# Two-layer modulated transformer with differential attention, retention, MLP and PEER routing

A Trainium2 kernel in Tile, and a series of changes to it. Each change is traced through the code, then its result is given.

The kernel keeps the 256 tokens as two tiles of 128 in `net.X` and streams weights through `slab`, which loads a `raw` tile and splits it into a rounded high part and a remainder. `mm3` then multiplies with three matmuls into one PSUM tile; `acc` and `wk` hand out such tiles, four slots each. `start` and `first_attention` do the first layer's projections and attention, `second_mixer` does the second layer's mixers, and `Keys` and `Peer` score and route the experts. Background generators in `net.bg`, advanced by `tick`, compute the modulation vectors that `start` does not, between slabs. The framework derives the waits for data dependencies from the traced reads and writes of tiles, while `issue_after` and `in_order` add only scheduling edges.

## The inputs

The reference program's inputs, by name, type and shape:

~~~text
x: float32 [1, 256, 1024]
c: float32 [1, 1024]
ctx: float32 [1, 256, 1024]
c_ctx: float32 [1024]
ada_w: float32 [2, 1024, 6144]
ada_b: float32 [2, 6144]
attn_w_in: float32 [1, 1024, 2304]
attn_w_out: float32 [1, 1024, 1024]
diff_lambda: float32 [1, 4, 64]
diff_subln_g: float32 [1, 128]
q_norm_g: float32 [1, 64]
k_norm_g: float32 [1, 64]
conv_w_in: float32 [1, 1024, 3072]
conv_w: float32 [1, 3, 1024]
conv_b: float32 [1, 1024]
conv_w_out: float32 [1, 1024, 1024]
mlp_w1: float32 [2, 1024, 4096]
mlp_w2: float32 [2, 4096, 1024]
ln_g: float32 [2, 2, 1024]
ln_b: float32 [2, 2, 1024]
mix_norm_g_2: float32 [1, 1024]
w_in_2: float32 [1, 1024, 6656]
ret_w_branch_2: float32 [1, 1024, 1024]
moba_q_gain_2: float32 [1, 64]
moba_k_gain_2: float32 [1, 64]
moba_w_branch_2: float32 [1, 512, 1024]
rel_bias_2: float32 [32, 8]
w_out_2: float32 [1, 1024, 1024]
ffn_norm_g_2: float32 [1, 1024]
peer_w_q_2: float32 [1, 1024, 2048]
peer_sub_keys_2: float32 [1, 8, 2, 128, 128]
peer_u_2: float32 [1, 16384, 1024]
peer_v_2: float32 [1, 16384, 1024]
~~~

## The kernel

This version passes the check below. Parts that the changes do not touch are left out, as marked.

~~~python
import math
from contextlib import ExitStack, contextmanager, nullcontext
import numpy as np
import concourse.bass as bass
import concourse.tile as tile
from concourse import mybir
F32 = mybir.dt.float32
F32R = mybir.dt.float32r
BF16 = mybir.dt.bfloat16
I32 = mybir.dt.int32
U32 = mybir.dt.uint32
AF = mybir.ActivationFunctionType
OP = mybir.AluOpType
AX = mybir.AxisListType
PSUM = bass.MemoryType.PSUM
DRAM = bass.MemoryType.DRAM
D = 1024
KD = 8
S = 256
NT = 2
HID = 4096
ALPHA = float(4 ** 0.25)
EPS = 1e-6
NEG = -1e30
GRID_W = 64
LAM_INIT = 0.8 - 0.6 * math.exp(0.0)
RECT = ((0, 1, 16), (1, 2, 8), (2, 4, 5), (4, 8, 3), (8, 16, 1))
NCAND = sum((b - a) * w for a, b, w in RECT)
TL = 384
RES = 2
ALAG = 2
LEAD = 2
EARLY = 45
SPARE = 1.6
RATE = 5
HOT, LAG = 8, 4
PE = mybir.EngineType.PE
ORDERED = (mybir.EngineType.Activation, mybir.EngineType.DVE, mybir.EngineType.Pool, PE)
KEYS = ((1, 0), (0, 1), (2, 0), (3, 0), (1, 1), (2, 1), (3, 1))
# ... lines 40 to 75 left out
class Net:
    def __init__(self, tc, ins, out, dbg):
        self.tc, self.nc, self.i, self.out, self.dbg = tc, tc.nc, ins, out, dbg
        self.bg = []
        self.n, self.pace, self.credit = 0, 1.2, 0.0
        self.normed = None
        self.mod, self.gate, self.loose = {}, {}, set()
    def name(self, p):
        self.n += 1
        return f"{p}{self.n}"
    def dump(self, key, ap):
        if self.dbg and key in self.dbg:
            self.nc.sync.dma_start(self.dbg[key], ap)
    def tick(self):
        self.credit += self.pace
        while self.credit >= 1.0:
            self.credit -= 1.0
            if self.bg and next(self.bg[0], 0) is None:
                self.bg.pop(0)
    def finish(self, g):
        for _ in g:
            pass
        if g in self.bg:
            self.bg.remove(g)
    def mm3(self, ps, a, b, ak, bk, start, stop):
        nc = self.nc
        nc.tensor.matmul(ps, ak(a[0]), bk(b[0]), start=start, stop=False, skip_group_check=True)
        nc.tensor.matmul(ps, ak(a[0]), bk(b[1]), start=False, stop=False, skip_group_check=True)
        self.last = nc.tensor.matmul(ps, ak(a[1]), bk(b[0]), start=False, stop=stop, skip_group_check=True)
    def slab(self, src, k0, c0, w=512, pool=None, early=False):
        nc = self.nc
        if not early:
            self.tick()
        raw = self.raw.tile([128, 2, 512], F32, name="raw")
        nc.sync.dma_start(raw[:, :, :w], src[k0 * 128:(k0 + 2) * 128, c0:c0 + w].rearrange("(k p) n -> p k n", p=128))
        pool = pool or self.wsp
        hi = pool.tile([128, 2, 512], F32R, name="whi")
        lo = pool.tile([128, 2, 512], F32R, name="wlo")
        after = None if early else self.normed
        with self.tc.issue_after(after.ins) if after else nullcontext():
            self.high = nc.scalar.activation(hi[:, :, :w], raw[:, :, :w], AF.Copy)
        self.low = nc.vector.tensor_tensor(lo[:, :, :w], raw[:, :, :w], hi[:, :, :w].bitcast(F32), op=OP.subtract)
        return hi, lo
    def split(self, full, hi, lo):
        self.rounded = self.nc.scalar.activation(hi, full, AF.Copy)
        return self.nc.vector.tensor_tensor(lo, full, hi.bitcast(F32), op=OP.subtract)
    def acc(self):
        return self.ps.tile([128, 512], F32, name="acc", bufs=4)
    def wk(self):
        return self.ps.tile([128, 512], F32, name="wk", bufs=4)
    def rsqrt(self, x, n):
        nc = self.nc
        p = self.sm
        t = p.tile([128, 16], I32, name="rs_i")
        y = p.tile([128, 16], F32, name="rs_y", bufs=8)
        z = p.tile([128, 16], F32, name="rs_z")
# ... lines 132 to 138 left out
    def rsqrt_of_sum(self, ss):
        nc = self.nc
        v = self.sm.tile([128, 1], F32, name="rv_v")
        nc.vector.tensor_scalar(v, ss, -4.0 / D, -4.0 * EPS, op0=OP.mult, op1=OP.add)
        y = self.sm.tile([128, 1], F32, name="rv_y")
        z = self.sm.tile([128, 1], F32, name="rv_z")
        q = self.sm.tile([128, 1], F32, name="rv_q")
# ... lines 146 to 148 left out
        o = self.sm.tile([128, 1], F32, name="rv_o", bufs=6)
        nc.vector.scalar_tensor_tensor(o, z, 3.0, y, op0=OP.add, op1=OP.mult)
        return o
    def rms(self, src):
        nc = self.nc
        j = self.wd.tile([128, D], BF16, name="junk", bufs=1)
        ss = self.sm.tile([128, 1], F32, name="rms_s")
        nc.scalar.activation(j, src, AF.Square, accum_out=ss)
        return self.rsqrt_of_sum(ss)
    def transpose_in(self, src, t, hT, A=None, B=None, kd=KD):
        nc = self.nc
        sl = slice(t * 128, (t + 1) * 128)
        for g in range(kd // 4):
            ks = slice(g * 4, g * 4 + 4)
            pair = isinstance(hT, tuple)
            full = self.wd.tile([128, 4, 128], F32, name="full", bufs=3) if pair else hT[:, ks, sl]
# ... lines 165 to 185 left out
    def hT(self):
        return tuple(self.hp.tile([128, KD, S], F32R, name="hT", bufs=4) for _ in range(2))
    def x8(self, shape, dt=F32):
        return self.xp.tile(shape, dt, name="x8", bufs=3)
    def bcast(self, src, off, n=D, name="gb", pool=None, bufs=2):
        g = (pool or self.wd).tile([128, n], F32, name=name, bufs=bufs)
        self.nc.gpsimd.dma_start(g, bass.AP(tensor=src.tensor, offset=src.offset + off, ap=[[0, 128], [1, n]]))
        return g
    def lin_T(self, src, c0, n, acts, k=KD, skew=(), last=None, early=()):
        for c in range(0, n, 512):
            w = min(512, n - c)
            slabs = {}
            for p0 in range(0, len(acts), 2):
                pair = acts[p0:p0 + 2]
                ps = [self.acc() for _ in pair]
                for k0 in range(0, k, 2):
                    if k0 not in slabs:
                        slabs[k0] = self.slab(src, k0, c0 + c, w, last if c + 512 >= n else None, c // 512 in early)
                order = [(k0, x) for k0 in range(0, k, 2) for x in range(len(pair))]
                if c // 512 in skew:
                    order.sort(key=lambda o: o[1])
                for k0, x in order:
                    h, t = pair[x]
                    s = slice(t * 128, (t + 1) * 128)
                    for m in range(2):
                        kk = k0 + m
                        self.mm3(ps[x][:, :w], h, slabs[k0], lambda a: a[:, kk, s], lambda b: b[:, m, :w],
                                 kk == 0, kk == k - 1)
                    if k0 + 2 == k:
                        yield (h, t), c // 512, ps[x]
# ... lines 216 to 227 left out
    def lin_F(self, hT, src, c0, first=False):
        if first:
            for (h, t), c, ps in self.lin_T(src, c0, 512, [(hT, 0), (hT, 1)], skew=(0,), early=(0,)):
                o = self.wd.tile([128, 512], F32, name="mr", bufs=2)
# ... lines 232 to 248 left out
    def ada_sums(self, l, g):
        nc = self.nc
        w, ab = self.i["ada_w"][l], self.i["ada_b"]
        self.mod[l, g] = t = self.cp.tile([128, 2, 8], F32, name=f"m{l}{g}")
        raw, stage, acc = {}, [], None
        def product(f, acc):
# ... lines 255 to 263 left out
            b = self.adp.tile([128, 512], F32, name="adab", bufs=1)[:, :256]
# ... lines 265 to 269 left out
            def gate():
                nc.vector.tensor_tensor(b, p[:, :256], b, op=OP.add)
                self.gate[l, g] = gt = self.dr.tile([D], F32, name=f"gate{l}{g}")
                for j in range(4):
                    nc.gpsimd.dma_start(gt[j * 256:(j + 1) * 256], b[32 * j:32 * j + 1, :])
            return gate
        for n in range(2 * KD + 3):
# ... lines 277 to 284 left out
            if n < 2 * KD:
                f, k = divmod(n, KD)
                raw[n] = self.adp.tile([128, 1024], F32, name="adaw", bufs=3)
# ... lines 288 to 302 left out
    def ada_products(self, l, g):
        nc = self.nc
        ps = self.wk()
        w = self.i["ada_w"][l]
        b = self.adp.tile([128, 512], F32, name="adab", bufs=1)
        ab = self.i["ada_b"]
        nc.gpsimd.memset(b, 0.0)
        for j in range(4):
            nc.gpsimd.dma_start(b[32 * j:32 * j + 1, :],
                                bass.AP(tensor=ab.tensor, offset=ab.offset + l * 6144 + g * 2048 + j * 512,
                                        ap=[[512, 1], [1, 512]]))
        raw = {}
        for n in range(2 * KD + 1):
            if n < 2 * KD:
                k, f = divmod(n, 2)
                raw[n] = self.adp.tile([128, 1024], F32, name="adaw", bufs=3)
                nc.sync.dma_start(raw[n].rearrange("p (j c) -> p j c", j=4),
                                  w[k * 128:(k + 1) * 128, g * 2048:(g + 1) * 2048].rearrange(
                                      "p (j f c) -> p f j c", j=4, f=2)[:, f])
            if n > 0:
                k, f = divmod(n - 1, 2)
                with self.tc.issue_after(self.last.ins):
                    for j in range(4):
                        x = nc.tensor.matmul(ps[32 * j:32 * j + 32, f * 256:(f + 1) * 256], self.cT[:, k, :],
                                             raw[n - 1][:, j * 256:(j + 1) * 256], start=(n == 1), stop=(k == KD - 1),
                                             tile_position=(0, 32 * j), skip_group_check=True)
                        self.loose.add(x.ins.name)
            if n < 2 * KD:
                yield 1
        nc.vector.tensor_tensor(b, ps, b, op=OP.add)
        self.mod[l, g] = self.ada_fm(b, f"m{l}{g}")
        if g:
            gt = self.dr.tile([D], F32, name=f"gate{l}{g}")
            for j in range(2):
                r = 32 * (j if g == 1 else 2 + j)
                nc.gpsimd.dma_start(gt[j * 512:(j + 1) * 512], b[r:r + 1, :])
            self.gate[l, g] = gt
        yield None
    def ada_fm(self, rows, name):
# ... lines 342 to 345 left out
        t = self.cp.tile([128, 2, 8], F32, name=name)
# ... lines 347 to 349 left out
    def add_norm(self, t, ps, gate):
        nc = self.nc
        r = self.wd.tile([128, D], F32, name="resid", bufs=RES)
        sm = self.sm.tile([128, 2], F32, name="ln_s")
# ... lines 354 to 358 left out
        nm = self.sm.tile([128, 1], F32, name="ln_m")
        nc.vector.scalar_tensor_tensor(nm, sm[:, 0:1], sm[:, 1:2], self.rD, op0=OP.add, op1=OP.mult)
        j = self.wd.tile([128, D], BF16, name="junk", bufs=1)
        ss = self.sm.tile([128, 1], F32, name="ln_q")
# ... lines 363 to 366 left out
    def affine_x(self, t, r, g, b):
        nc = self.nc
        nc.vector.tensor_tensor(self.X[:, t, :], r, g, op=OP.mult)
        nc.vector.tensor_tensor(self.X[:, t, :], self.X[:, t, :], b, op=OP.add)
    def affine_fm(self, gcol, bcol, sc, sh, name):
        nc = self.nc
        A = self.cp.tile([128, 8], F32, name=name + "A")
        B = self.cp.tile([128, 8], F32, name=name + "B")
        nc.vector.scalar_tensor_tensor(A, sc, 1.0, gcol, op0=OP.add, op1=OP.mult)
        nc.vector.scalar_tensor_tensor(B, sc, 1.0, bcol, op0=OP.add, op1=OP.mult)
        nc.vector.tensor_tensor(B, B, sh, op=OP.add)
        return A, B
    def mlp(self, l, hT, done, vectors):
# ... lines 380 to 382 left out
        def up(j):
            hid = self.x8([128, 2, 4, S], F32R)
            hids[j] = (hid[:, 0], hid[:, 1])
            for bs, ts, ps in self.lin_F(hT, w1, j * 512, first=(j == 0)):
                r = self.wd.tile([128, 512], F32, name="mr", bufs=2).rearrange("p (n t) -> p n t", n=ps.shape[1])
# ... lines 388 to 409 left out
        with self.tc.tile_pool(name=f"wx{l}", bufs=4, reuse_waits="tile") as wx:
            up(0)
            for j in range(8):
# ... lines 413 to 416 left out
                down(j, wx)
def staggered(n, first, second, lag):
    held = {}
    for k in range(n + lag):
        if k < n:
            held[k] = first(k)
        if k >= lag:
            second(k - lag, held.pop(k - lag))
def rope_apply(net, z, nh, cosT, sinT, dst, halfview, rstd=None):
    nc = net.nc
    n = nh * 64
    t1 = net.wa.tile([128, 512], F32, name="rp1", bufs=1)
    t2 = net.wa.tile([128, 512], F32, name="rp2", bufs=1)
# ... lines 430 to 448 left out
def head_rms(net, z, nh, scale=None):
    nc = net.nc
    n = nh * 64
    j = net.wa.tile([128, 512], F32, name="rp1", bufs=1)
    nc.scalar.activation(j[:, :n], z, AF.Square, scale=1.0 if scale is None else scale)
    ss = net.sm.tile([128, 8], F32, name="hss")
# ... lines 455 to 459 left out
    return r
def trans4(net, src, dst, n=4, vector=False):
    nc = net.nc
    p = net.wk()
    for k in range(n):
        nc.tensor.transpose(p[:, k * 128:(k + 1) * 128], src[:, k * 128:(k + 1) * 128], net.ident)
    p = p[:, :n * 128].rearrange("p (k t) -> p k t", k=n)
    if vector:
        nc.vector.tensor_copy(dst, p)
    else:
        nc.scalar.activation(dst, p, AF.Copy)
def softmax_rows(net, sc, e):
    nc = net.nc
    m = net.sm.tile([128, 1], F32, name="smx")
    nc.vector.tensor_reduce(m, sc, axis=AX.X, op=OP.max, negate=True)
    ss = net.sm.tile([128, 1], F32, name="sms")
    net.exp = nc.scalar.activation(e, sc, AF.Exp, bias=m, accum_out=ss)
    r = net.sm.tile([128, 1], F32, name="smr")
    nc.vector.reciprocal(r, ss)
    return r
def start(net, hL, hC):
    nc, tc, i = net.nc, net.tc, net.i
    w = i["attn_w_in"][0]
    m00 = net.cp.tile([128, 2, KD, 2], F32, name="m00")
    acts = [(hC, 0), (hC, 1), (hL, 0), (hL, 1)]
    ps = [net.acc() for _ in acts]
    with tc.tile_pool(name="start", bufs=1, reuse_waits="tile") as st:
        bias = st.tile([128, 2, KD], F32, name="bias")
        nc.sync.dma_start(bias, i["k_b00"])
        sel = st.tile([128, 2], F32, name="sel")
        nc.sync.dma_start(sel, i["k_sel"])
        f = {m: net.x8([128, KD, S]) for m in (1, 0)}
        sl, block, half, mod = {}, {}, {}, {}
        def modulation(k):
            if k % 2 == 0 and k:
                sl[k] = sl[k + 1] = net.slab(w, k, 512)
            a = st.tile([128, KD, 2, 128], F32, name="a00", bufs=3)
            nc.sync.dma_start(a, i["k_a00"][k])
            if k % 2 == 0:
                for m, nm in ((1, "k_ctxT"), (0, "k_xT")):
                    nc.sync.dma_start(f[m][:, k:k + 2, :], i[nm][:, k:k + 2, :])
            if k == 0:
                sl[k] = sl[k + 1] = net.slab(w, k, 512)
            p = net.wk()
            for kk in range(KD):
                j = 32 * (kk % 4)
                block[k] = nc.tensor.matmul(p[j:j + 32, 0:256], net.cT[:, kk, :], a[:, kk].rearrange("p s n -> p (s n)"),
                                 start=(kk < 4), stop=(kk >= 4), tile_position=(0, j), skip_group_check=True)
            r = st.tile([128, 2, 128], F32, name="r00", bufs=2)
            nc.scalar.activation(r.rearrange("p s n -> p (s n)"), p[:, 0:256], AF.Copy)
            p = net.wk()
            if k:
                products(k - 1, (0, 1))
            for s in range(2):
                with tc.issue_after(half[k - 1].ins) if k else nullcontext():
                    mod[k] = nc.tensor.matmul(p[:, 2 * s:2 * s + 2], r[:, s, :], sel, start=True, stop=True)
            nc.vector.tensor_scalar(m00[:, 0, k, :], p[:, 0:2], bias[:, 0, k:k + 1], None, op0=OP.add)
            nc.vector.tensor_scalar(m00[:, 1, k, :], p[:, 2:4], bias[:, 1, k:k + 1], 1.0, op0=OP.add, op1=OP.add)
            for m, h in ((1, hC), (0, hL)):
                x = f[m][:, k, :]
                nc.vector.tensor_scalar(x, x, m00[:, 1, k, m:m + 1], m00[:, 0, k, m:m + 1], op0=OP.mult, op1=OP.add)
                net.first_done = net.split(x, h[0][:, k, :], h[1][:, k, :])
        def products(k, js):
            for j in js:
                h, t = acts[j]
                s = slice(t * 128, (t + 1) * 128)
                with tc.issue_after((block[k + 1] if j < 2 else mod[k + 1]).ins) if k < KD - 1 else nullcontext():
                    net.mm3(ps[j], h, sl[k], lambda q: q[:, k, s], lambda b: b[:, k % 2, :], k == 0, k == KD - 1)
                if j == 1:
                    half[k] = net.last
        for k in range(KD):
            modulation(k)
            if k:
                products(k - 1, (2, 3))
        products(KD - 1, range(4))
    return list(zip(acts, ps))
def first_attention(net, hL, hC, kps):
    nc, tc, i = net.nc, net.tc, net.i
    w = i["attn_w_in"][0]
    with tc.tile_pool(name="at", bufs=1, reuse_waits="tile") as ap:
        net.wa = ap
        qA = net.wd.tile([128, 4, S], F32, name="gb", bufs=2)
        kA = net.x8([128, 4, 512])
        qB = net.wd.tile([128, 4, S], F32, name="gb", bufs=2)
        kB = ap.tile([128, 2, 512], F32, name="kB")
        vA = net.x8([128, 4, 512])
        vB = ap.tile([128, 4, 128], F32, name="vB")
# ... lines 547 to 549 left out
        lv = ap.tile([128, 4, 64], F32, name="lv")
        nc.gpsimd.dma_start(lv, bass.AP(tensor=i["diff_lambda"].tensor, offset=i["diff_lambda"].offset,
                                        ap=[[0, 128], [64, 4], [1, 64]]))
        gt = ap.tile([128, NT, 6, 64], F32, name="gt")
# ... lines 554 to 556 left out
        for t in range(NT):
            for a, g in ((0, gq), (2, gk)):
                nc.gpsimd.tensor_tensor(gt[:, t, a, :], net.tabs[:, t, 0, :], g, op=OP.mult)
                for u in range(2):
                    sv = net.tabs[:, t, 1, :].rearrange("p (a u w) -> p a u w", a=2, u=2)[:, :, u, :]
                    gv = g.rearrange("p (a u w) -> p a u w", a=2, u=2)[:, :, 1 - u, :]
                    dv = gt[:, t, a + 1, :].rearrange("p (a u w) -> p a u w", a=2, u=2)[:, :, u, :]
                    nc.gpsimd.tensor_tensor(dv, sv, gv, op=OP.mult)
        lat = [(hL, 0), (hL, 1)]
        ctx = [(hC, 0), (hC, 1)]
        def key_tile(h, t):
            return (2 if h is hL else 0) + t
        def qk_chunk(acts, dstq):
            for (h, t), ps in acts:
                o = net.wa.tile([128, 512], F32, name="qk_o", bufs=2)
                if h is hL:
                    rope_apply(net, ps, 8, *((net.tabs[:, t, 0, :], net.tabs[:, t, 1, :]) if dstq is kA else
                                        (gt[:, t, 4, :], gt[:, t, 5, :])), o, (2, 16))
                else:
                    nc.scalar.activation(o, ps, AF.Copy)
                kt = key_tile(h, t) if dstq is kA else t
                trans4(net, o, dstq[:, :, kt * 128:(kt + 1) * 128])
        qk_chunk(kps, kA)
        qk_chunk(((a, ps) for a, c, ps in net.lin_T(w, 0, 512, lat)), qA)
        nc.gpsimd.tensor_scalar(gs, gs, 1.0 - LAM_INIT, 0.0, op0=OP.mult, op1=OP.add)
        lj = ap.tile([128, 64], F32, name="lj")
        ls = ap.tile([128, 2], F32, name="ls")
        with tc.issue_after(net.low.ins):
            for a in range(2):
                nc.vector.scalar_tensor_tensor(lj, lv[:, 2 * a, :], 1.0, lv[:, 2 * a + 1, :], op0=OP.mult,
                                               op1=OP.mult, accum_out=ls[:, a:a + 1])
        with tc.issue_after(net.high.ins):
            nc.scalar.activation(ls, ls, AF.Exp)
        nlam = ap.tile([128, 1], F32, name="nlam")
# ... lines 591 to 593 left out
        def a_weights(t, only=None):
            s = slice(t * 128, (t + 1) * 128)
            ps = {}
            def scores(h):
                e = net.wd.tile([128, 2, 512], F32, name="resid", bufs=RES)
                r = []
                sc = [net.wk(), net.acc() if only else net.wk()]
                for u in range(2):
                    rr = slice(64 * u, 64 * u + 64)
                    nc.tensor.matmul(sc[u], qA[rr, h, s], kA[rr, h, :], start=True, stop=True)
                for u in range(2):
                    r.append(softmax_rows(net, sc[u], e[:, u, :]))
                nr = net.sm.tile([128, 1], F32, name="nr")
                nc.vector.tensor_tensor(nr, r[1], nlam, op=OP.mult)
# ... lines 608 to 610 left out
            def turn(h, e):
                net.tick()
                ps[h] = ap.tile([128, 4, 128], F32, name="pT", bufs=4)
                trans4(net, e[:, 0, :], ps[h])
# ... lines 615 to 618 left out
        def a_out(t, ps):
# ... lines 620 to 625 left out
            j = ap.tile([128, 512], F32, name="rp1", bufs=1)
            nc.scalar.activation(j, o_ps, AF.Square)
            ss = net.sm.tile([128, 8], F32, name="hss")
# ... lines 629 to 631 left out
            o = ap.tile([128, 512], F32, name="qk_o", bufs=2)
# ... lines 633 to 637 left out
        def a_turn_out(t, o):
            s = slice(t * 128, (t + 1) * 128)
            f = ap.tile([128, 4, 128], F32, name="pT", bufs=4)
            trans4(net, o, f)
            net.split(f, yT[0][:, 0:4, s], yT[1][:, 0:4, s])
        for (h, t), c, ps in net.lin_T(w, 2048, 256, ctx + lat):
            kt = key_tile(h, t)
            rs = head_rms(net, ps[:, 0:128], 2)
            o = net.wa.tile([128, 128], F32, name="bk_o", bufs=2)
# ... lines 647 to 654 left out
            od = net.wa.tile([128, 2, 2, 64], F32, name="bk_d", bufs=2)
# ... lines 656 to 658 left out
        for (h, t), c, ps in net.lin_T(w, 1536, 512, lat):
            rs = head_rms(net, ps, 8)
            o = net.wa.tile([128, 512], F32, name="qk_o", bufs=2)
# ... lines 662 to 681 left out
        def b_turn(n, e):
            net.tick()
            for u in range(2):
                trans4(net, e[:, u, :], e[:, u, :].rearrange("p (k t) -> p k t", k=4), vector=(u == 1))
# ... lines 686 to 700 left out
        def out1(n, e):
            oa[1] = a_out(1, p1)
# ... lines 703 to 718 left out
def conv_mix(net, hT, vec, yT):
# ... lines 720 to 723 left out
    with tc.tile_pool(name="cv", bufs=1, reuse_waits="tile") as cp:
        for half in range(2):
            gc = cp.tile([128, 4, S], F32, name="gc", bufs=2)
            up = cp.tile([128, 4, S + 2], F32, name="up", bufs=2)
            y = cp.tile([128, 4, S], F32, name="cy", bufs=2)
# ... lines 729 to 744 left out
def second_mixer(net, hT, rs, done, ahead):
# ... lines 746 to 748 left out
    with tc.tile_pool(name="m2", bufs=1, reuse_waits="tile") as mp:
# ... lines 750 to 756 left out
        for a in range(2):
            for (h, t), c, ps in net.lin_T(w, 512 * a, 512, act, skew=(0,) if a == 0 else (), early=(0,) if a == 0 else ()):
                o = mp.tile([128, 512], F32, name="qk_o", bufs=2)
                dr = net.sm.tile([128, 8], F32, name="dr")
# ... lines 761 to 766 left out
        def r_scores(h):
# ... lines 768 to 775 left out
            p = mp.tile([128, 3, 128], F32, name="rp", bufs=3)
# ... lines 777 to 780 left out
        def r_out(h, p):
# ... lines 782 to 791 left out
            for t in range(NT):
                mv = net.sm.tile([128, 4, 2], F32, name="gn_m")
                for k in range(4):
                    st = net.sm.tile([128, 6], F32, name="gn_s")
                    nc.vector.bn_stats(st, o_ps[t][:, k * 128:(k + 1) * 128])
                    nc.vector.bn_aggr(mv[:, k, :], st)
                ve = net.sm.tile([128, 4], F32, name="gn_v")
# ... lines 799 to 806 left out
        mqk = mp.tile([128, 2, 4, S], F32, name="mqk")
        mv_ = mp.tile([128, NT, 512], F32, name="mvv")
        for a, g in ((0, gq), (1, gk)):
            for (h, t), c, ps in net.lin_T(w, 3072 + 512 * a, 512, act):
                hr = head_rms(net, ps, 8, rs[:, t:t + 1])
                o = mp.tile([128, 512], F32, name="qk_o", bufs=2)
# ... lines 813 to 817 left out
        for (h, t), c, ps in net.lin_T(w, 4096, 512, act):
            nc.scalar.activation(mv_[:, t, :], ps, AF.Copy, scale=rs[:, t:t + 1])
        aT = net.hp.tile([128, 2, 4, S], F32R, name="hT", bufs=4)
        aT = (aT[:, 0], aT[:, 1])
        o_m, b_m = [net.acc() for _ in range(NT)], {}
        def m_scores(k):
            g, t = divmod(k, NT)
            n = (t + 1) * 128
            if t == 0:
                b_m[0] = mp.tile([128, 2, 256], F32, name="bias", bufs=2)
                for u in range(2):
                    nc.gpsimd.dma_start(b_m[0][:, u], bass.AP(
                        tensor=net.scr.tensor, offset=net.scr.offset + (2 * g + u) * 128 * TL + 127,
                        ap=[[TL - 1, 128], [1, 256]]))
            sc = [net.wk() for _ in range(2)]
            for u in range(2):
                r = slice(64 * u, 64 * u + 64)
                nc.tensor.matmul(sc[u][:, :n], mqk[r, 0, g, t * 128:(t + 1) * 128], mqk[r, 1, g, :n],
                                 start=True, stop=True)
            e = mp.tile([128, 2, 256], F32, name="sme", bufs=3)[:, :, :n]
            for u in range(2):
                nc.vector.tensor_tensor(e[:, u], sc[u][:, :n], b_m[0][:, u, 256 - n:256], op=OP.add)
                rr = softmax_rows(net, e[:, u], e[:, u])
                nc.vector.tensor_scalar(e[:, u], e[:, u], rr, None, op0=OP.mult)
            return e
        def m_turn(k, e):
            n = 2 * (k % NT + 1)
            pT = mp.tile([128, 4, 128], F32, name="pT", bufs=2)
            p = net.wk()
            for j in range(n):
                u, kt = divmod(j, n // 2)
                nc.tensor.transpose(p[:, j * 128:(j + 1) * 128], e[:, u, kt * 128:(kt + 1) * 128], net.ident)
            nc.scalar.activation(pT[:, :n, :], p[:, :n * 128].rearrange("p (k t) -> p k t", k=n), AF.Copy)
            return pT
        def m_out(k, pT):
            g, t = divmod(k, NT)
            for kt in range(t + 1):
                for u in range(2):
                    h = 2 * g + u
                    nc.tensor.matmul(o_m[t][64 * u:64 * u + 64, g * 128:(g + 1) * 128], mv_[:, kt, h * 64:h * 64 + 64],
                                     pT[:, u * (t + 1) + kt, :], start=(kt == 0), stop=(kt == t),
                                     tile_position=(0, 64 * u), skip_group_check=True)
        rg = net.lin_T(w, 2048, 1024, act)
        def gated(n):
            for _, ((h, t), c, ps) in zip(range(n or 4), rg):
                s = slice(c * 512, (c + 1) * 512)
                g = mp.tile([128, 512], F32, name="qk_o", bufs=2)
                nc.scalar.activation(g, ps, AF.Silu, scale=rs[:, t:t + 1])
                nc.vector.tensor_tensor(ro[:, t, s], ro[:, t, s], g, op=OP.mult)
        held = {}
        with in_order(tc, (PE,)):
            for k in range(11):
                if k >= 3:
                    m_out(k - 3, held.pop(k - 3))
                if k < 8:
                    held[k] = m_scores(k)
                if 2 <= k < 10:
                    held[k - 2] = m_turn(k - 2, held[k - 2])
                if k in (1, 9):
                    gated(2)
        for t in range(NT):
            f = mp.tile([128, 4, 128], F32, name="pT", bufs=2)
            nc.vector.tensor_copy(f, o_m[t].rearrange("p (k t) -> p k t", k=4))
            s = slice(t * 128, (t + 1) * 128)
            net.split(f, aT[0][:, :, s], aT[1][:, :, s])
        gated(0)
        m = [net.wd.tile([128, D], F32, name="gb", bufs=2) for _ in range(NT)]
        sg = [net.wd.tile([128, D], F32, name="resid", bufs=RES) for _ in range(NT)]
        for (h, t), c, ps in net.lin_T(w, 5632, 1024, act):
            nc.scalar.activation(sg[t][:, c * 512:(c + 1) * 512], ps, AF.Sigmoid,
                                 scale=rs[:, t:t + 1])
        for (h, t), c, ps in net.lin_T(i["moba_w_branch_2"][0], 0, 1024, [(aT, 0), (aT, 1)], k=4):
            s = slice(c * 512, (c + 1) * 512)
            nc.vector.tensor_tensor(m[t][:, s], ps, sg[t][:, s], op=OP.mult)
        sg = [net.wd.tile([128, D], F32, name="resid", bufs=RES) for _ in range(NT)]
        for (h, t), c, ps in net.lin_T(w, 4608, 1024, act):
            nc.scalar.activation(sg[t][:, c * 512:(c + 1) * 512], ps, AF.Sigmoid,
                                 scale=rs[:, t:t + 1])
        rT = net.hT()
        for t in range(NT):
            net.transpose_in(ro[:, t, :], t, rT)
        mT = net.hT()
        for (h, t), c, ps in net.lin_T(i["ret_w_branch_2"][0], 0, 1024, [(rT, 0), (rT, 1)], skew=(0, 1)):
            s = slice(c * 512, (c + 1) * 512)
            nc.vector.tensor_tensor(sg[t][:, s], ps, sg[t][:, s], op=OP.mult)
            nc.vector.tensor_tensor(m[t][:, s], m[t][:, s], sg[t][:, s], op=OP.add)
            if c == 1:
                net.transpose_in(m[t], t, mT)
    with tc.tile_pool(name="wo", bufs=3, reuse_waits="tile") as wo:
        for t, c, ps in net.lin_by_tile(i["w_out_2"][0], mT, wo, 3):
            s = slice(c * 512, (c + 1) * 512)
            nc.vector.tensor_tensor(net.X[:, t, s], ps, net.X[:, t, s], op=OP.add)
            if c == 1:
                done(t)
            elif t == 1:
                ahead()
class Keys:
    def __init__(self, net, hT, rs, dst):
        self.net, self.hT, self.rs, self.dst = net, hT, rs, dst
        self.w = net.i["peer_w_q_2"][0]
        self.subT = net.hp.tile([128, 16, 128], F32, name="hT", bufs=4)
        net.nc.gpsimd.dma_start(self.subT, net.i["k_subT"])
        self.slabs = {c: self.load(c) for c in (0, 1)}
    def load(self, c):
        net, sl = self.net, []
        for k0 in range(0, KD, 2):
            if c == 1 and k0 < 6:
                sl.append(net.wd.tile([128, D], F32, name="gb" if k0 == 4 else "resid", bufs=2).rearrange(
                    "p (k n) -> p k n", k=2))
            elif c in (1, 2):
                sl.append(net.wsp.tile([128, 2, 512], F32R, name=("whi", "wlo")[c - 1]).bitcast(F32))
            else:
                sl.append(net.raw.tile([128, 2, 512], F32, name="raw"))
            net.nc.sync.dma_start(sl[-1], self.w[k0 * 128:(k0 + 2) * 128, c * 512:(c + 1) * 512].rearrange(
                "(k p) n -> p k n", p=128))
        return sl
    def scores(self, c, t, halves=1):
        net = self.net
# ... lines 936 to 939 left out
        for j in range(halves):
# ... lines 941 to 945 left out
            o, q = (net.wd.tile([128, 512], F32, name="mr", bufs=2)[:, :n * 128] for _ in range(2))
            nc.scalar.activation(o, ps, AF.Copy)
            q = q.rearrange("p (n t) -> p n t", n=n)
            trans4(net, o, q, n)
            p = net.wk()[:, :n * 128]
            for m in range(n):
                nc.tensor.matmul(p[:, m * 128:(m + 1) * 128], q[:, m, :], self.subT[:, c * 4 + j * n + m, :],
                                 start=True, stop=True)
            nc.scalar.activation(self.dst[t][:, c * 4 + j * n:c * 4 + j * n + n, :], p.rearrange("p (n k) -> p n k", n=n),
                                 AF.Copy, scale=self.rs[:, t:t + 1])
def top16(net, sp, src, n, name, v, f, scale):
    nc = net.nc
    ix = sp.tile([128, 16], U32, name=name + "i")
    s2 = sp.tile([128, 128], F32, name="ts", bufs=2)
    nc.vector.max(v[:, 0:8], src)
    nc.vector.max_index(ix[:, 0:8], v[:, 0:8], src)
    yield 0.5
    nc.vector.match_replace(s2[:, :n], v[:, 0:8], src, -3e38)
    nc.vector.max(v[:, 8:16], s2[:, :n])
    yield 0.5
    nc.vector.max_index(ix[:, 8:16], v[:, 8:16], s2[:, :n])
    if scale is None:
        nc.vector.tensor_copy(f, ix)
    else:
        nc.vector.tensor_scalar(f, ix, scale, None, op0=OP.mult)
    yield 0.4
@contextmanager
def in_order(tc, engines=ORDERED, loose=()):
    traced = tc.nc.cur_bb.bb.instructions
    n = len(traced)
    yield
    last = {}
    for x in traced[n:]:
        e = x.engine
        if e not in engines or x.name in loose:
            continue
        if e in last:
            tc.add_manual_dep(x, last[e].name, mybir.DependencyInfo(
                mybir.DependencyClass.NoSync, mybir.DependencyReason.DATA), reason="in order")
        last[e] = x
class Peer:
    def __init__(self, net, s, pools):
        self.net, self.s = net, s
        self.sp = sp = pools("route", 2)
        self.ef = [sp.tile([128, 128], F32, name=f"ef{t}", bufs=1) for t in range(NT)]
        self.v = [sp.tile([128, 8, 16], F32, name=f"v{t}", bufs=1) for t in range(NT)]
        self.iota = sp.tile([128, 128], F32, name="iota", bufs=1)
# ... lines 993 to 996 left out
    def route(self, t, h):
        net, sp, s = self.net, self.sp, self.s
        nc = net.nc
        one = sp.tile([128, 2, 16], F32, name="one")
        two = sp.tile([128, 2, 16], F32, name="two")
        both = sp.tile([128, 2, NCAND], F32, name="both")
# ... lines 1003 to 1013 left out
        pos = sp.tile([128, 16], F32, name="pos")
        yield from top16(net, sp, cs, NCAND, "t3", self.v[t][:, h, :], pos, None)
        j = sp.tile([128, 16, NCAND], F32, name="ej", bufs=1)
# ... lines 1017 to 1021 left out
    def softmax(self, t):
        nc, sp, v = self.net.nc, self.sp, self.v[t]
        m = sp.tile([128, 8], F32, name="gm")
# ... lines 1025 to 1030 left out
    def turn(self, t):
        net, sp = self.net, self.sp
        nc = net.nc
        x = sp.tile([128, 864], F32, name="ej", bufs=1)[:, :512].rearrange("p (a b) -> p a b", a=4)
# ... lines 1035 to 1071 left out
    def stream(self, s, aside=False):
        nc, us = self.net.nc, self.us
        raw = us.tile([128, 1024], F32, name="raw", bufs=3)
        nc.sync.dma_start(raw, self.net.i["k_ut"][s] if s < 128 else
                          self.net.i["peer_v_2"][0][(s - 128) * 128:(s - 127) * 128, :])
        hi = us.tile([128, 1024], F32R, name="uhi", bufs=3)
        lo = us.tile([128, 1024], F32R, name="ulo", bufs=3)
# ... lines 1079 to 1103 left out
    def times(self):
        while self.late:
            w, x = self.late.pop(0)
            self.net.nc.vector.tensor_tensor(w, w, x, op=OP.mult)
    def weights(self, e):
        net = self.net
        hi, lo = (self.wx[:, e % 4, j, :] for j in range(2))
        net.split(self.W[:, e, :], hi, lo)
        self.parts[-1 - e] = (hi, lo)
    def second(self, e):
        net = self.net
        w, v = self.parts.pop(-1 - e), self.parts.pop(128 + e)
        for t in range(NT):
            for c in range(2):
                net.mm3(self.acc[t, c], w, v, lambda x: x[:, t * 128:(t + 1) * 128],
                        lambda x: x[:, c * 512:(c + 1) * 512], e == 0, e == 127)
    def run(self, W, h2T, spill):
# ... lines 1121 to 1179 left out
        net.X = net.xp.tile([128, NT, D], F32, name="X")
# ... lines 1181 to 1187 left out
        for t in range(NT):
            for c in range(2):
                x = net.X[:, t, c * 512:(c + 1) * 512]
                nc.vector.tensor_tensor(x, x, self.acc[t, c], op=OP.add)
                (nc.scalar if c else nc.sync).dma_start(net.out[0, t * 128:(t + 1) * 128, c * 512:(c + 1) * 512], x)
def build(tc, ins, out, dbg=None):
    nc = tc.nc
    net = Net(tc, ins, out, dbg)
    i = ins
    with ExitStack() as es:
        def pools(st, reuse="pool"):
            return lambda name, bufs=1, **k: st.enter_context(tc.tile_pool(name=name, bufs=bufs, reuse_waits=reuse, **k))
        P = pools(es)
# ... lines 1201 to 1205 left out
        net.ident = P("ident").tile([128, 128], F32, name="ident")
        net.cp = P0("const")
        net.sm = P0("small", 4)
        net.hp = P0("acts", 1)
        cp = net.cp
        net.X = net.xp.tile([128, NT, D], F32, name="X")
        net.cT = cp.tile([128, KD, 32], F32, name="cT")
        craw = cp.tile([128, KD, 2], F32, name="craw")
        nc.sync.dma_start(craw, i["k_c"])
        nc.gpsimd.memset(net.cT, 0.0)
        warm = cp.tile([128, 1], F32, name="warm")
        nc.vector.memset(warm, 0.0)
        nc.scalar.activation(warm, warm, AF.Silu)
        nc.gpsimd.dma_start(net.ident, i["k_ident"])
        nc.scalar.activation(net.cT[:, :, 0:2], craw, AF.Silu)
        net.rD = cp.tile([128, 1], F32, name="rD")
        nc.vector.memset(net.rD, -1.0 / D)
        net.eps = cp.tile([128, 1], F32, name="eps")
        nc.vector.memset(net.eps, 4.0 * EPS)
        vec = cp.tile([128, 208], F32, name="vec")
        net.adab = lambda l, g, f: vec[:, 112 + (6 * l + 2 * g + f) * 8:120 + (6 * l + 2 * g + f) * 8]
        net.ones = cp.tile([128, 32], F32, name="ones")
# ... lines 1228 to 1230 left out
        net.raw = P0("raw", 4)
        net.wsp = P0("wsp", 5)
        with ExitStack() as e1:
            P1 = pools(e1)
            net.wd = P1("work", 2)
            e3 = ExitStack()
            net.adp = e3.enter_context(tc.tile_pool(name="adaw", bufs=1))
            hL, hC = net.hT(), net.hT()
            kps = start(net, hL, hC)
            nc.sync.dma_start(net.X, i["x"][0].rearrange("(t p) d -> p t d", p=128))
            net.tabs = cp.tile([128, NT, 4, 64], F32, name="tabs")
            nc.gpsimd.dma_start(net.tabs, i["k_tabs"].rearrange("t p a d -> p t a d"))
            net.decay = cp.tile([128, NT, 2, 8], F32, name="decay")
            nc.gpsimd.dma_start(net.decay, i["k_dec"].rearrange("t p a h -> p t a h"))
            net.causal = cp.tile([128, 128], F32, name="causal")
            nc.gpsimd.dma_start(net.causal, i["k_causal"])
            nc.gpsimd.dma_start(vec, i["k_vec"])
            g01, g02 = (net.ada_products(0, g) for g in (1, 2))
            net.bg = [g01, g02]
# ... lines 1250 to 1252 left out
            def after_norm(l, k, AB, then=None):
                box = {}
                def vectors():
                    with tc.issue_after(net.exp.ins):
                        nc.scalar.activation(warm, warm, AF.Sqrt)
                    box["gate"] = net.bcast(net.gate[l, k + 1], 0, name="gate", bufs=1)
                    box["g"] = net.bcast(i["ln_g"], (2 * l + k) * D)
                    box["b"] = net.bcast(i["ln_b"], (2 * l + k) * D)
                def done(t, ps):
# ... lines 1262 to 1266 left out
                    if t == 1:
                        net.normed = net.rounded
                        with tc.issue_after(last.ins):
                            for tt in range(NT):
                                net.affine_x(tt, box[tt], box["g"], box["b"])
# ... lines 1272 to 1275 left out
            def out_proj(src, yT, done, vectors, bufs):
                vectors()
                with tc.tile_pool(name="wo", bufs=bufs, reuse_waits="tile") as wo:
# ... lines 1279 to 1284 left out
            A, B = net.affine_fm(gcol(0, 0), bcol(0, 0), m02[:, 0, :], m01[:, 1, :], "af0")
# ... lines 1286 to 1290 left out
            def AB1():
                if not af1:
                    net.finish(g10)
                    m10 = net.mod[1, 0]
                    af1.append(net.affine_fm(gcol(0, 1), bcol(0, 1), m10[:, 1, :], m10[:, 0, :], "af1"))
                return af1[0]
# ... lines 1297 to 1299 left out
            net.scr = net.dr.tile([8, 128, TL], F32, name="scr")
            rb = net.wd.tile([33, 8], F32, name="rb", bufs=1)
            nc.vector.memset(rb, NEG)
            nc.gpsimd.dma_start(rb[0:32, :], i["rel_bias_2"])
            oh = net.wd.tile([128, 512], F32, name="mr", bufs=2)[:33, :TL]
# ... lines 1305 to 1307 left out
            bt = net.wd.tile([128, 512], F32, name="mr", bufs=2)[:8, :TL]
            nc.scalar.activation(bt, p[0:8, :TL], AF.Copy)
            row = net.dr.tile([8, TL], F32, name="row")
# ... lines 1311 to 1318 left out
            A, B = net.affine_fm(gcol(1, 0), bcol(1, 0), m12[:, 0, :], m11[:, 1, :], "af2")
# ... lines 1320 to 1323 left out
            rs = net.sm.tile([128, NT], F32, name="rs_in", bufs=1)
            def scale1(t):
                nc.vector.tensor_copy(rs[:, t:t + 1], net.rms(net.X[:, t, :]))
            A2 = cp.tile([128, 8], F32, name="af3A")
            B2 = cp.tile([128, 8], F32, name="af3B")
# ... lines 1329 to 1334 left out
            rs2 = net.sm.tile([128, NT], F32, name="rs_peer", bufs=1)
            spill = net.dr.tile([S, D], F32, name="spill")
            ones = cp.tile([128, 128], F32, name="ones128")
            nc.vector.memset(ones, 1.0)
            def done2(t):
                net.dump(f"x5_{t}", net.X[:, t, :])
                nc.scalar.dma_start(spill[t * 128:(t + 1) * 128, :], net.X[:, t, :])
                if t == 0:
                    tail["T"] = net.hp.tile([128, KD, S], F32, name="hT", bufs=4)
                last = net.transpose_in(net.X[:, t, :], t, tail["T"], vec[:, 104:112])
                with tc.issue_after(last.ins), tc.issue_after(net.shifted.ins):
                    nc.vector.tensor_copy(rs2[:, t:t + 1], net.rms(net.X[:, t, :]))
                    diag = net.wd.tile([128, 512], F32, name="mr", bufs=2)[:, :128]
# ... lines 1348 to 1351 left out
            def operand():
                lo = net.xp.tile([128, KD, S], F32R, name="X")
                tail["h2T"] = (net.x8([128, KD, S], F32R), lo)
                for t in range(NT):
                    sl = slice(t * 128, (t + 1) * 128)
                    for g in range(2):
                        ks = slice(g * 4, g * 4 + 4)
                        full = net.wd.tile([128, 4, 128], F32, name="full", bufs=3)
# ... lines 1360 to 1363 left out
            def ahead():
                sc = [net.x8([128, 16, 128]) for _ in range(NT)]
                tail["keys"] = Keys(net, tail["T"], rs2, sc)
                tail["peer"] = Peer(net, sc, lambda n, bufs: P2(n, bufs, side="right"))
                tail["keys"].scores(0, 0, 2)
                for _ in tail["peer"].route(0, 0):
                    pass
# ... lines 1371 to 1382 left out
        W = P2("weights", 1).tile([128, 128, S], F32, name="W")
        with in_order(tc):
            pr.run(W, tail["h2T"], spill)
_INS = ['x', 'ada_w', 'ada_b', 'attn_w_in', 'attn_w_out', 'diff_lambda', 'diff_subln_g', 'q_norm_g', 'k_norm_g',
# ... lines 1387 to 1402 left out
def kernel(**inputs):
# ... lines 1404 to 1407 left out
    for n, a in arrays(inputs).items():
        ins[f"in_{n}"] = a
        aps[n] = nc.dram_tensor(f"in_{n}", a.shape, mybir.dt.from_np(a.dtype), kind="ExternalInput").ap()
    out = nc.dram_tensor("out_0_dram", (1, S, D), F32, kind="ExternalOutput").ap()
# ... lines 1412 to 1416 left out
~~~

## The check

Each version is built for the chip and then run in the instruction-level simulator with its race detector on. The run must end, and the outputs must be finite and agree with the reference within bounds. A version can fail by a data race (a PSUM bank conflict among them), a semaphore race, a deadlock, NaN or inf, wrong values, a read of memory that it has not written, or a refusal by the build. The simulator fills memory that was never written with NaN and refuses most reads of bytes that still belong to an earlier tile. Tile gives a tile its slot at its first write; tiles of one tag take their slots in the order in which the code first writes them, while other ready work may be reordered; a deadlock over slots is found when the kernel is built.

## Change 1, to the kernel above

~~~diff
--- before.py
+++ after.py
@@ -578,6 +578,7 @@
                 trans4(net, o, dstq[:, :, kt * 128:(kt + 1) * 128])
         qk_chunk(kps, kA)
         qk_chunk(((a, ps) for a, c, ps in net.lin_T(w, 0, 512, lat)), qA)
+        nc.sync.dma_start(net.X, i["x"][0].rearrange("(t p) d -> p t d", p=128))
         nc.gpsimd.tensor_scalar(gs, gs, 1.0 - LAM_INIT, 0.0, op0=OP.mult, op1=OP.add)
         lj = ap.tile([128, 64], F32, name="lj")
         ls = ap.tile([128, 2], F32, name="ls")
@@ -924,8 +925,8 @@
             if c == 1 and k0 < 6:
                 sl.append(net.wd.tile([128, D], F32, name="gb" if k0 == 4 else "resid", bufs=2).rearrange(
                     "p (k n) -> p k n", k=2))
-            elif c in (1, 2):
-                sl.append(net.wsp.tile([128, 2, 512], F32R, name=("whi", "wlo")[c - 1]).bitcast(F32))
+            elif c == 1:
+                sl.append(net.wsp.tile([128, 2, 512], F32R, name="whi").bitcast(F32))
             else:
                 sl.append(net.raw.tile([128, 2, 512], F32, name="raw"))
             net.nc.sync.dma_start(sl[-1], self.w[k0 * 128:(k0 + 2) * 128, c * 512:(c + 1) * 512].rearrange(
@@ -943,16 +944,21 @@
                 nc.tensor.matmul(ps, self.hT[:, k, t * 128:(t + 1) * 128],
                                  self.slabs[c][k // 2][:, k % 2, j * n * 128:(j + 1) * n * 128],
                                  start=(k == 0), stop=(k == KD - 1))
-            o, q = (net.wd.tile([128, 512], F32, name="mr", bufs=2)[:, :n * 128] for _ in range(2))
-            nc.scalar.activation(o, ps, AF.Copy)
-            q = q.rearrange("p (n t) -> p n t", n=n)
-            trans4(net, o, q, n)
-            p = net.wk()[:, :n * 128]
-            for m in range(n):
-                nc.tensor.matmul(p[:, m * 128:(m + 1) * 128], q[:, m, :], self.subT[:, c * 4 + j * n + m, :],
-                                 start=True, stop=True)
-            nc.scalar.activation(self.dst[t][:, c * 4 + j * n:c * 4 + j * n + n, :], p.rearrange("p (n k) -> p n k", n=n),
-                                 AF.Copy, scale=self.rs[:, t:t + 1])
+            self.keys(ps, t, c * 4 + j * n, n, self.rs[:, t:t + 1])
+    def pairs(self, c, hT):
+        for (h, t), _, ps in self.net.lin_T(self.w, c * 512, 512, [(hT, 0), (hT, 1)]):
+            self.keys(ps, t, c * 4, 4, 1.0)
+    def keys(self, ps, t, m0, n, scale):
+        net = self.net
+        nc = net.nc
+        o, q = (net.wd.tile([128, 512], F32, name="mr", bufs=2)[:, :n * 128] for _ in range(2))
+        nc.scalar.activation(o, ps, AF.Copy)
+        q = q.rearrange("p (n t) -> p n t", n=n)
+        trans4(net, o, q, n)
+        p = net.wk()[:, :n * 128]
+        for m in range(n):
+            nc.tensor.matmul(p[:, m * 128:(m + 1) * 128], q[:, m, :], self.subT[:, m0 + m, :], start=True, stop=True)
+        nc.scalar.activation(self.dst[t][:, m0:m0 + n, :], p.rearrange("p (n k) -> p n k", n=n), AF.Copy, scale=scale)
 def top16(net, sp, src, n, name, v, f, scale):
     nc = net.nc
     ix = sp.tile([128, 16], U32, name=name + "i")
~~~

The change adds a load of `x` into `net.X` in `first_attention`, gives chunk 2 of `Keys.load` `raw` tiles instead of `wlo` tiles, and moves the tail of `scores` into `keys`, beside a new `pairs`. Two things are to be checked: whether `net.X` holds no updated value when the added load writes it, and whether chunk 2's `raw` tiles can get slots without a circular wait on chunk 0's readers.

`build` loads `x` into `net.X` after `start`, and the added line copies the same `x` over it. `affine_x` updates `net.X` from the residual `r`, formed behind a projection of what `first_attention` produces. At the added load the tile holds only the input.

`load(0)` takes four `raw` tiles, for `k0` = 0, 2, 4, 6, and so all of `net.raw = P0("raw", 4)`. Its readers are `scores(0, 0, 2)` in `ahead` and the pair `(0, 1)`, which `KEYS` lists before `(2, 0)`. Chunk 2 can take the four slots with no circle through chunk 0.

Chunk 3 takes the same `else` branch. Its first `raw` tile finds all four slots held by chunk 2, whose readers are the matmuls of `(2, 0)` and `(2, 1)`. `KEYS` runs `(2, 0), (3, 0), (1, 1), (2, 1)`. The `ps` tiles of `scores` share a tag, so that of `(2, 1)` is first written after that of `(3, 0)`. The latter's first matmul reads chunk 3's first slab. Chunk 3 waits for `(2, 1)`, `(2, 1)` for `(3, 0)`, and `(3, 0)` for chunk 3: a deadlock.

Verdict: it deadlocks.

Result: the version deadlocked.

~~~text
DeadlockException: Deadlock detected!
Tile uhi_9889 (needed by I-9891, InstActivation from kernel.py::1085) is waiting for a slot of tag 'uhi' (without tag= or offset=, a tile's tag is its name) of pool 'stream' (bufs=3); all of that tag's slots are held by uhi_9500, uhi_9506, uhi_9849.
Tile raw_9969 (needed by I-9970, InstDMACopy from kernel.py::1081) is waiting for a slot of tag 'raw' (without tag= or offset=, a tile's tag is its name) of pool 'stream' (bufs=3); all of that tag's slots are held by raw_9847, raw_9887, raw_9925.
Tile raw_9442 (needed by I-9443, InstDMACopy from kernel.py::932) is waiting for a slot of tag 'raw' (without tag= or offset=, a tile's tag is its name) of pool 'raw' (bufs=4); all of that tag's slots are held by raw_9410, raw_9412, raw_9414, raw_9416.
[cut]
~~~

## Change 2, to the kernel above

This one passes the check and is taken as given; a later change starts from it.

~~~diff
--- before.py
+++ after.py
@@ -1211,7 +1211,7 @@
         net.X = net.xp.tile([128, NT, D], F32, name="X")
         net.cT = cp.tile([128, KD, 32], F32, name="cT")
         craw = cp.tile([128, KD, 2], F32, name="craw")
-        nc.sync.dma_start(craw, i["k_c"])
+        nc.scalar.dma_start(craw, i["k_c"])
         nc.gpsimd.memset(net.cT, 0.0)
         warm = cp.tile([128, 1], F32, name="warm")
         nc.vector.memset(warm, 0.0)
~~~

## Change 3, on top of change 2

~~~diff
--- before.py
+++ after.py
@@ -485,26 +485,43 @@
     ps = [net.acc() for _ in acts]
     with tc.tile_pool(name="start", bufs=1, reuse_waits="tile") as st:
         bias = st.tile([128, 2, KD], F32, name="bias")
-        nc.sync.dma_start(bias, i["k_b00"])
+        nc.gpsimd.dma_start(bias, i["k_b00"])
         sel = st.tile([128, 2], F32, name="sel")
-        nc.sync.dma_start(sel, i["k_sel"])
+        nc.gpsimd.dma_start(sel, i["k_sel"])
+        zero = st.tile([128, 512], BF16, name="zero")
+        nc.vector.memset(zero, 0.0)
+        def keep_busy(n):
+            p = net.wk()
+            for _ in range(n):
+                r = nc.tensor.matmul(p, zero[:, :128], zero, start=True, stop=True)
+            return r
         f = {m: net.x8([128, KD, S]) for m in (1, 0)}
-        sl, block, half, mod = {}, {}, {}, {}
+        sl, block, half, mod, idle = {}, {}, {}, {}, None
         def modulation(k):
+            nonlocal idle
             if k % 2 == 0 and k:
                 sl[k] = sl[k + 1] = net.slab(w, k, 512)
             a = st.tile([128, KD, 2, 128], F32, name="a00", bufs=3)
             nc.sync.dma_start(a, i["k_a00"][k])
-            if k % 2 == 0:
+            if k == 0:
+                idle = keep_busy(16)
+            elif k == 1:
+                with tc.issue_after(mod[0].ins):
+                    idle = keep_busy(8)
+            if k < 2 or k % 2 == 0:
+                ks = slice(k, k + (1 if k < 2 else 2))
                 for m, nm in ((1, "k_ctxT"), (0, "k_xT")):
-                    nc.sync.dma_start(f[m][:, k:k + 2, :], i[nm][:, k:k + 2, :])
+                    nc.sync.dma_start(f[m][:, ks, :], i[nm][:, ks, :])
             if k == 0:
                 sl[k] = sl[k + 1] = net.slab(w, k, 512)
             p = net.wk()
             for kk in range(KD):
                 j = 32 * (kk % 4)
-                block[k] = nc.tensor.matmul(p[j:j + 32, 0:256], net.cT[:, kk, :], a[:, kk].rearrange("p s n -> p (s n)"),
-                                 start=(kk < 4), stop=(kk >= 4), tile_position=(0, j), skip_group_check=True)
+                with tc.issue_after(idle.ins) if k < 2 and kk == 0 else nullcontext():
+                    block[k] = nc.tensor.matmul(p[j:j + 32, 0:256], net.cT[:, kk, :],
+                                                a[:, kk].rearrange("p s n -> p (s n)"), start=(kk < 4), stop=(kk >= 4),
+                                                tile_position=(0, j), skip_group_check=True)
+            net.begun = block[min(k, 4)]
             r = st.tile([128, 2, 128], F32, name="r00", bufs=2)
             nc.scalar.activation(r.rearrange("p s n -> p (s n)"), p[:, 0:256], AF.Copy)
             p = net.wk()
@@ -578,6 +595,7 @@
                 trans4(net, o, dstq[:, :, kt * 128:(kt + 1) * 128])
         qk_chunk(kps, kA)
         qk_chunk(((a, ps) for a, c, ps in net.lin_T(w, 0, 512, lat)), qA)
+        nc.sync.dma_start(net.X, i["x"][0].rearrange("(t p) d -> p t d", p=128))
         nc.gpsimd.tensor_scalar(gs, gs, 1.0 - LAM_INIT, 0.0, op0=OP.mult, op1=OP.add)
         lj = ap.tile([128, 64], F32, name="lj")
         ls = ap.tile([128, 2], F32, name="ls")
@@ -1216,7 +1234,6 @@
         warm = cp.tile([128, 1], F32, name="warm")
         nc.vector.memset(warm, 0.0)
         nc.scalar.activation(warm, warm, AF.Silu)
-        nc.gpsimd.dma_start(net.ident, i["k_ident"])
         nc.scalar.activation(net.cT[:, :, 0:2], craw, AF.Silu)
         net.rD = cp.tile([128, 1], F32, name="rD")
         nc.vector.memset(net.rD, -1.0 / D)
@@ -1237,12 +1254,14 @@
             net.adp = e3.enter_context(tc.tile_pool(name="adaw", bufs=1))
             hL, hC = net.hT(), net.hT()
             kps = start(net, hL, hC)
-            nc.sync.dma_start(net.X, i["x"][0].rearrange("(t p) d -> p t d", p=128))
+            with tc.issue_after(net.begun.ins):
+                nc.gpsimd.dma_start(net.ident, i["k_ident"])
             net.tabs = cp.tile([128, NT, 4, 64], F32, name="tabs")
-            nc.gpsimd.dma_start(net.tabs, i["k_tabs"].rearrange("t p a d -> p t a d"))
             net.decay = cp.tile([128, NT, 2, 8], F32, name="decay")
+            net.causal = cp.tile([128, 128], F32, name="causal")
+            with tc.issue_after(net.begun.ins):
+                nc.gpsimd.dma_start(net.tabs, i["k_tabs"].rearrange("t p a d -> p t a d"))
             nc.gpsimd.dma_start(net.decay, i["k_dec"].rearrange("t p a h -> p t a h"))
-            net.causal = cp.tile([128, 128], F32, name="causal")
             nc.gpsimd.dma_start(net.causal, i["k_causal"])
             nc.gpsimd.dma_start(vec, i["k_vec"])
             g01, g02 = (net.ada_products(0, g) for g in (1, 2))
~~~

The change adds dummy `keep_busy` matmuls to `start`, splits its first input loads, moves small loads to the Pool queue, and issues the loads of `net.ident` and `net.X` later. Two things are to be checked: whether the `issue_after` edges through `idle`, `mod` and `block` form no cycle with each other or the `wk` slots, and whether `net.X` and `net.ident` are written before every read.

`keep_busy(16)` is traced first, and the `kk == 0` matmul of `block[0]` follows its last matmul through `idle`. `mod[0]` comes next, then `keep_busy(8)` behind `mod[0]`, `block[1]` behind that, `products(0, (0, 1))` behind `block[1]`, and `mod[1]` behind `half[0]`. Each edge points to an instruction already traced. The `wk` tiles are first written as idle, block, mod, idle, block, mod; the fifth takes the first one's slot, whose only users are the 16 dummy matmuls over the cleared `zero`, and the sixth takes that of `block[0]`, released by the `AF.Copy` into `r`. No circle forms. The loads of `f` cover 0, 1, 2–3, 4–5 and 6–7, all eight `k`.

`start` never uses `net.ident` or `net.X`, and `net.bg` is empty while it ticks. `net.ident` is loaded right after it, ahead of the `trans4` calls in `qk_chunk`. The load of `net.X` covers all 256 rows and is traced before the residual reads; up to it `first_attention` uses `kps` and projections of `hL`. A completion wait orders each reader behind its load.

Verdict: it passes the check.

Result: the version passed the check.

## Change 4, on top of change 3

~~~diff
--- before.py
+++ after.py
@@ -1234,6 +1234,7 @@
         warm = cp.tile([128, 1], F32, name="warm")
         nc.vector.memset(warm, 0.0)
         nc.scalar.activation(warm, warm, AF.Silu)
+        nc.gpsimd.dma_start(net.ident, i["k_ident"])
         nc.scalar.activation(net.cT[:, :, 0:2], craw, AF.Silu)
         net.rD = cp.tile([128, 1], F32, name="rD")
         nc.vector.memset(net.rD, -1.0 / D)
@@ -1254,14 +1255,12 @@
             net.adp = e3.enter_context(tc.tile_pool(name="adaw", bufs=1))
             hL, hC = net.hT(), net.hT()
             kps = start(net, hL, hC)
-            with tc.issue_after(net.begun.ins):
-                nc.gpsimd.dma_start(net.ident, i["k_ident"])
+            nc.sync.dma_start(net.X, i["x"][0].rearrange("(t p) d -> p t d", p=128))
             net.tabs = cp.tile([128, NT, 4, 64], F32, name="tabs")
+            nc.gpsimd.dma_start(net.tabs, i["k_tabs"].rearrange("t p a d -> p t a d"))
             net.decay = cp.tile([128, NT, 2, 8], F32, name="decay")
+            nc.gpsimd.dma_start(net.decay, i["k_dec"].rearrange("t p a h -> p t a h"))
             net.causal = cp.tile([128, 128], F32, name="causal")
-            with tc.issue_after(net.begun.ins):
-                nc.gpsimd.dma_start(net.tabs, i["k_tabs"].rearrange("t p a d -> p t a d"))
-            nc.gpsimd.dma_start(net.decay, i["k_dec"].rearrange("t p a h -> p t a h"))
             nc.gpsimd.dma_start(net.causal, i["k_causal"])
             nc.gpsimd.dma_start(vec, i["k_vec"])
             g01, g02 = (net.ada_products(0, g) for g in (1, 2))
~~~

The change moves the `net.ident` load back before `start` and restores the table loads without `net.begun` and a `net.X` load in `build`, while the load in `first_attention` stays. Two things are to be checked: whether both loads of `net.X` precede every update of it and are ordered with its readers, and whether `net.ident` and `net.tabs` are complete before their first use without the `net.begun` blocks.

`net.X` is now written by two transfers of the same 256 rows of `x`, one after `start` and one behind the `qA` chunk in `first_attention`. Both are issued from SP, and the Trainium skill's DMA page says that one queue does not order two transfers. The framework sees two writes of one tile and makes the second wait for the first one's completion. `affine_x` updates `net.X` only behind a projection that needs the attention's output, so neither load can overwrite an update. The residual readers are traced after the second load and wait for it.

`net.ident` is loaded before `start`, which reads none of it; the first `trans4` is in `first_attention` and waits for that transfer. `first_attention` needs `kps` and the attribute `net.tabs`, so its reads of `net.tabs`, in `gt` and `rope_apply`, are traced after the table load. `net.begun` is a PE matmul, and `issue_after` adds edges only for instructions on that matmul's engine. The Pool transfers took no order from it, so dropping the blocks removes none. Data dependencies still order every first use.

Verdict: it passes the check.

Result: the version passed the check.
